# A change to a kernel

A Trainium2 kernel in Tile. Each change is traced through the code before it is run; then its result is given, and at the end why.

## The inputs

From the reference program:

~~~python
D_MODEL = 1024
BATCH = 1
SEQ = 512
DEPTH = 2
N_META = 16
CHUNK = 64
META_PAD = CHUNK - N_META
CONV_K = 4
D_FF = 2816
LRU_WIDTH = D_MODEL // 4
LRU_HEADS = 4
LRU_BLOCK = LRU_WIDTH // LRU_HEADS
LRU_C = 8.0
SSD_HEADS = 8
SSD_HEADDIM = 64
SSD_INNER = SSD_HEADS * SSD_HEADDIM
SSD_GROUPS = 2
SSD_HPG = SSD_HEADS // SSD_GROUPS
SSD_STATE = 64
SSD_CONV_DIM = SSD_INNER + 2 * SSD_GROUPS * SSD_STATE
DN_HEADS = 4
DN_DK = 64
DN_DV = 64
DN_CONV_DIM = DN_HEADS * (2 * DN_DK + DN_DV)
MIX_WIDTH = LRU_WIDTH + SSD_INNER + DN_HEADS * DN_DV
IN_SIZES = (LRU_WIDTH, LRU_WIDTH,
            SSD_INNER, SSD_CONV_DIM, SSD_HEADS,
            DN_CONV_DIM, DN_HEADS * DN_DV, DN_HEADS, DN_HEADS)
D_IN = sum(IN_SIZES)
IN_OFFSETS = [int(s) for s in np.cumsum(IN_SIZES)[:-1]]
DEEPNORM_ALPHA = (2 * DEPTH) ** 0.25
DEEPNORM_BETA = (8 * DEPTH) ** -0.25
FFN_RES = 0.5
LN_EPS = 1e-5
RMS_EPS = 1e-6
kernel_name = 'hymba_deepnorm_lru_ssd_deltanet_macaron'
F32 = jnp.float32
~~~

The reference program's inputs, by name, type and shape:

~~~text
x: float32 [1, 512, 1024]
meta: float32 [16, 1024]
ln_g: float32 [2, 3, 1024]
ln_b: float32 [2, 3, 1024]
ffn_w_gate: float32 [2, 2, 1024, 2816]
ffn_w_up: float32 [2, 2, 1024, 2816]
ffn_w_down: float32 [2, 2, 2816, 1024]
w_in: float32 [2, 1024, 2832]
lru_conv_w: float32 [2, 4, 256]
lru_conv_b: float32 [2, 256]
lru_w_a: float32 [2, 4, 64, 64]
lru_b_a: float32 [2, 256]
lru_w_x: float32 [2, 4, 64, 64]
lru_b_x: float32 [2, 256]
lru_lambda: float32 [2, 256]
ssd_conv_w: float32 [2, 4, 768]
ssd_conv_b: float32 [2, 768]
ssd_dt_bias: float32 [2, 8]
ssd_a_log: float32 [2, 8]
ssd_d: float32 [2, 8]
ssd_norm_w: float32 [2, 512]
dn_conv_w: float32 [2, 4, 768]
dn_a_log: float32 [2, 4]
dn_dt_bias: float32 [2, 4]
dn_norm_w: float32 [2, 64]
w_out: float32 [2, 1024, 1024]
~~~

## The kernel

This version passes the check below. Parts that the changes do not touch are left out, as marked.

~~~python
from contextlib import ExitStack
import concourse.bass as bass
import concourse.tile as tile
from concourse import mybir
from concourse._compat import with_exitstack
from concourse.masks import make_identity
F32 = mybir.dt.float32
F32R = mybir.dt.float32r
I32 = mybir.dt.int32
AF = mybir.ActivationFunctionType
ALU = mybir.AluOpType
AX = mybir.AxisListType
P = 128
D = 1024
KD = 8
FF = 2816
NF = 22
META = 16
NTOK = (272, 256)
ALPHA = 4.0 ** 0.25
C_FFN = 0.25 / ALPHA
C_MIX = 1.0 / ALPHA
LN_EPS = 1e-5 / (ALPHA * ALPHA)
RMS_EPS = 1e-6
HID_BUFS = 11
GROUPS = (3, 3, 3, 3, 3, 3, 2, 2)
ROW_LN_G, ROW_LN_B = 0, 48
ROW_LCW, ROW_LCB, ROW_LBA, ROW_LBX, ROW_LAM = 96, 112, 116, 120, 124
ROW_SCW, ROW_SCB, ROW_SNW, ROW_DCW, ROW_DNW = 128, 176, 188, 196, 244
NROW = 246
class Trunk:
    def __init__(self, ctx, tc, ins, out):
        self.ctx, self.tc, self.nc = ctx, tc, tc.nc
        self.ins, self.out = ins, out
        pool = lambda name, bufs, **kw: ctx.enter_context(tc.tile_pool(name=name, bufs=bufs, **kw))
        self.cp = pool("cp", 1)
        self.wr = pool("wr", 3)
        self.wh = pool("wh", 6)
        self.hp = pool("hp", 1)
        self.hid = pool("hid", HID_BUFS)
        self.wk = pool("wk", 2)
        self.mx = pool("mx", 1)
        self.ap = pool("ap", 2)
        self.dr = pool("dr", 1, space=bass.MemoryType.DRAM)
        self.psg = pool("psg", 3, space=bass.MemoryType.PSUM)
        self.psd = pool("psd", 2, space=bass.MemoryType.PSUM)
# ... lines 47 to 49 left out
    def tl(self, pool, shape, tag, dt=F32, **kw):
        self.n_alloc += 1
        return pool.tile(list(shape), dt, tag=tag, name=f"{tag}_{self.n_alloc}", **kw)
    def consts(self):
        nc, ins = self.nc, self.ins
        self.ident = self.tl(self.cp, [P, P], "ident")
        make_identity(nc, self.ident)
        self.onesd = self.tl(self.cp, [P, P], "onesd")
        nc.vector.memset(self.onesd, 1.0 / D)
        self.hh = [self.tl(self.hp, [P, KD, n], f"hh{u}", F32R) for u, n in enumerate(NTOK)]
        self.hl = [self.tl(self.hp, [P, KD, n], f"hl{u}", F32R) for u, n in enumerate(NTOK)]
        self.acc = [None, None]
        self.res = [self.tl(self.dr, [P, KD, n], f"res{u}") for u, n in enumerate(NTOK)]
        self.par = self.tl(self.cp, [P, NROW], "par")
        self.ones = self.tl(self.cp, [P, P], "ones")
        nc.gpsimd.memset(self.ones, 1.0)
        self.tri = self.tl(self.cp, [P, P], "tri")
        nc.gpsimd.affine_select(self.tri, self.ones, pattern=[[1, P]], compare_op=ALU.is_ge, fill=0.0, base=0, channel_multiplier=-1)
        self.bd = self.block_ones(64, "bd")
        self.bdtri = self.tl(self.cp, [P, P], "bdtri")
        nc.gpsimd.tensor_tensor(self.bdtri, self.tri, self.bd, ALU.mult)
        self.tri2 = self.tl(self.cp, [P, 64], "tri2")
        nc.gpsimd.tensor_tensor(self.tri2, self.bdtri[:, 0:64], self.bdtri[:, 64:128], ALU.add)
        self.eye2 = self.tl(self.cp, [P, 64], "eye2")
        nc.gpsimd.tensor_tensor(self.eye2, self.ident[:, 0:64], self.ident[:, 64:128], ALU.add)
        self.mask = []
        for k in (1, 2, 4, 8, 16, 32):
            m = self.block_ones(2 * k, f"mask{k}")
            v = m.rearrange("p (b c) -> p b c", c=2 * k)
            nc.gpsimd.memset(v[:, :, :k], 0.0)
            nc.gpsimd.affine_select(m, m, pattern=[[2 * k, P // (2 * k)], [0, 2 * k]], compare_op=ALU.is_ge, fill=0.0, base=k - 1, channel_multiplier=-1)
            self.mask.append(m)
        self.pm = self.tl(self.cp, [P, 1], "pm")
        nc.vector.tensor_reduce(self.pm, self.eye2[:, 0:META], axis=AX.X, op=ALU.add)
        self.halo = self.tl(self.cp, [P, 14, 3], "halo")
        self.lcar = self.tl(self.cp, [P, 2], "lcar")
    def block_ones(self, c, tag):
        nc = self.nc
        t = self.tl(self.cp, [P, P], tag)
        pat = [[-c, P // c], [0, c]]
        nc.gpsimd.affine_select(t, self.ones, pattern=pat, compare_op=ALU.is_ge, fill=0.0, base=0, channel_multiplier=1)
        pat = [[c, P // c], [0, c]]
        nc.gpsimd.affine_select(t, t, pattern=pat, compare_op=ALU.is_ge, fill=0.0, base=c - 1, channel_multiplier=-1)
        return t
    def load_params(self):
        nc, ins = self.nc, self.ins
# ... lines 96 to 109 left out
        for r0, src in rows:
# ... lines 111 to 128 left out
        def row(nm, n):
            t = self.tl(self.cp, [P, n], nm)
            nc.gpsimd.dma_start(t, ins[nm].rearrange("l h -> (l h)").partition_broadcast(P))
            return t
# ... lines 133 to 136 left out
        def halves(nm, n):
            r = row(nm, 2 * n)
            t = self.tl(self.cp, [P, n], nm + "_h")
            for h in range(2):
                nc.vector.tensor_copy(t[64 * h:64 * h + 64], r[64 * h:64 * h + 64].rearrange("p (n h) -> p n h", h=2)[:, :, h])
            return t
# ... lines 143 to 147 left out
    def load_gates(self, l):
        nc, ins = self.nc, self.ins
        self.wgate = self.tl(self.cp, [P, 2, 2, P], "wgate")
        nc.gpsimd.memset(self.wgate, 0.0)
        for gi, nm in enumerate(("lru_w_a", "lru_w_x")):
            for h in range(2):
                src = ins[nm][l].rearrange("(k h) i o -> h i k o", h=2)[h]
                nc.gpsimd.dma_start(self.wgate[64 * h:64 * h + 64, gi, :, 64 * h:64 * h + 64], src)
# ... lines 156 to 191 left out
    def new_acc(self, u):
        self.acc[u] = self.tl(self.ap, [P, KD, 272], "acc")[:, :, :NTOK[u]]
    def slab(self, src, ncol=P):
        nc = self.nc
        raw = self.tl(self.wr, [P, KD, P], "wr")
        srcs = src if isinstance(src, list) else [(0, src)]
        for c0, s in srcs:
            nc.sync.dma_start(raw[:, :, c0:c0 + s.shape[2]], s)
        hi = self.tl(self.wh, [P, KD, P], "wh", F32R)
        lo = self.tl(self.wh, [P, KD, P], "wl", F32R)
        nc.scalar.copy(hi[:, :, :ncol], raw[:, :, :ncol])
        nc.vector.tensor_tensor(lo[:, :, :ncol], raw[:, :, :ncol], hi[:, :, :ncol].bitcast(F32), ALU.subtract)
        return hi, lo
    def gemm(self, out, terms):
        mm = []
        for wh, wl, xh, xl in terms:
            mm.append((wh, xh))
        for wh, wl, xh, xl in terms:
            mm.append((wl, xh))
            mm.append((wh, xl))
        for i, (w, x) in enumerate(mm):
            self.nc.tensor.matmul(out, w, x, start=(i == 0), stop=(i == len(mm) - 1))
    def split(self, hi, lo, src):
        self.nc.scalar.copy(hi, src)
        self.nc.vector.tensor_tensor(lo, src, hi.bitcast(F32), ALU.subtract)
    def ffn(self, l, j, off=(0, 0)):
        nc, ins = self.nc, self.ins
        wg, wu, wd = ins["ffn_w_gate"][l, j], ins["ffn_w_up"][l, j], ins["ffn_w_down"][l, j]
        N = [n - o for n, o in zip(NTOK, off)]
        X = [[(self.hh[u][:, k, off[u]:], self.hl[u][:, k, off[u]:]) for k in range(KD)] for u in range(2)]
        slabs = {}
        def col_slab(w, nm, f):
            if (nm, f) not in slabs:
                slabs[nm, f] = self.slab(w[:, f * P:f * P + P].rearrange("(k p) c -> p k c", p=P))
            return slabs[nm, f]
        hidden = {}
        def gate_up(f, u):
# ... lines 229 to 242 left out
            hidden[f, u] = h
        def down(fs, u, first):
            n = N[u]
            for m in range(KD):
# ... lines 247 to 264 left out
        for g, ng in enumerate(GROUPS):
# ... lines 266 to 280 left out
            else:
                for u in range(2):
# ... lines 283 to 285 left out
                    yield u
    def rsqrt(self, y, v, tmp):
        nc = self.nc
        nc.vector.tensor_scalar(y.bitcast(I32), v.bitcast(I32), 1, None, ALU.logical_shift_right)
        nc.vector.tensor_scalar(y.bitcast(I32), y.bitcast(I32), -1, 0x5F3759DF, ALU.mult, ALU.add)
        for _ in range(3):
            nc.vector.tensor_tensor(tmp, y, y, ALU.mult)
            nc.vector.scalar_tensor_tensor(tmp, tmp, -0.5, v, ALU.mult, ALU.mult)
            nc.vector.scalar_tensor_tensor(y, tmp, 1.5, y, ALU.add, ALU.mult)
    def layer_norm(self, u, row, off=0, final=False, keep=False):
# ... lines 296 to 314 left out
        blocks = []
# ... lines 316 to 320 left out
        nb = len(blocks)
# ... lines 322 to 339 left out
        for m in range(KD):
            nc.vector.scalar_tensor_tensor(a[m], a[m], g[m], rp, ALU.mult, ALU.mult)
            if final:
                nc.scalar.activation(a[m], a[m], AF.Identity, bias=b[m])
                continue
            hi = self.hh[u][:, m, off:]
            nc.scalar.activation(hi, a[m], AF.Identity, bias=b[m])
            nc.vector.scalar_tensor_tensor(self.hl[u][:, m, off:], a[m], b[m], hi.bitcast(F32), ALU.add, ALU.subtract)
        if keep:
            for m in range(KD):
                nc.gpsimd.tensor_tensor(a[m], self.hh[u][:, m].bitcast(F32), self.hl[u][:, m].bitcast(F32), ALU.add)
            nc.sync.dma_start(self.res[u], self.acc[u])
    def col(self, r):
        return self.par[:, r:r + 1]
    def project(self, l, u, cols):
        w = self.ins["w_in"][l]
        srcs, c = [], 0
        for c0, n in cols:
            srcs.append((c, w[:, c0:c0 + n].rearrange("(k p) c -> p k c", p=P)))
            c += n
        hi, lo = self.slab(srcs, ncol=c)
        ps = self.tl(self.psg, [P, 512], "g")[:c, :NTOK[u]]
        self.gemm(ps, [(hi[:, k, :c], lo[:, k, :c], self.hh[u][:, k], self.hl[u][:, k]) for k in range(KD)])
        return ps
    def conv(self, u, idx, ps, wrow, kt, brow=None, dst=None):
        nc = self.nc
        n = NTOK[u]
        raw = self.tl(self.wk, [P, 3 + 272], "fh")
        if u == 0:
            nc.gpsimd.memset(raw[:, 0:3], 0.0)
        else:
            nc.gpsimd.tensor_copy(raw[:, 0:3], self.halo[:, idx])
        nc.scalar.copy(raw[:, 3:3 + n], ps)
        cv = self.tl(self.wk, [P, 272], "fs")[:, :n] if dst is None else dst
        nc.scalar.activation(cv, ps, AF.Identity, scale=self.col(wrow + 3 * kt), bias=0.0 if brow is None else self.col(brow))
        for j in (2, 1, 0):
            nc.vector.scalar_tensor_tensor(cv, raw[:, j:j + n], self.col(wrow + j * kt), cv, ALU.mult, ALU.add)
        if u == 0:
            nc.gpsimd.tensor_copy(self.halo[:, idx], raw[:, n:n + 3])
        return cv
    def silu2(self, x, n, dst=None, tag=None):
        nc = self.nc
        t = self.tl(self.wk, [P, 272], "ft")[:, :n]
        nc.scalar.activation(t, x, AF.Tanh)
        return t
    def small_times(self, l, u):
        nc = self.nc
        n = NTOK[u]
        ps = self.project(l, u, [(1792, 8), (2824, 8)])
        sm = self.tl(self.mx, [16, 272], "sm")
        nc.scalar.copy(sm[:, :n], ps)
        return sm
    def blocks(self, u):
        return [(0, META), (META, P), (META + P, P)] if u == 0 else [(0, P), (P, P)]
    def dn_project(self, l, u):
        nc = self.nc
        n = NTOK[u]
        kqs, vs = [], []
        for bi, (o, w) in enumerate(self.blocks(u)):
# ... lines 399 to 421 left out
    def dn_times(self, l, u, sm):
        nc = self.nc
        nc_ = 5 if u == 0 else 4
        T = lambda nm, **kw: self.tl(self.mx, [P, 5, 2], "dt_" + nm, **kw)[:, :nc_]
        ps = self.tl(self.psd, [P, 512], "d")
# ... lines 427 to 450 left out
        nc.vector.tensor_tensor(xa, xa, bc(self.d_dtb), ALU.add)
        g = T("g", bufs=2)
        self.softplus(g, xa, [P, nc_, 2])
        nc.vector.tensor_tensor(g, g, bc(self.d_a), ALU.mult)
        if u == 0:
            nc.vector.tensor_scalar(g[:, 0], g[:, 0], self.pm, None, ALU.mult)
        ps = self.tl(self.psd, [P, 512], "d")
        w2 = nc_ * 2
        pg = ps[:, :w2].rearrange("p (c j) -> p c j", j=2)
        pt = ps[:, 64:64 + w2].rearrange("p (c j) -> p c j", j=2)
        nc.tensor.matmul(pg, self.bdtri, g, start=True, stop=True)
        nc.tensor.matmul(pt, self.bd, g, start=True, stop=True)
        gcs, ne, dend, etot = T("gcs", bufs=2), T("ne", bufs=2), T("dend", bufs=2), T("etot", bufs=2)
        nc.vector.tensor_copy(gcs, pg)
        nc.scalar.activation(ne, pg, AF.Exp)
        nc.vector.tensor_scalar(ne, ne, -1.0, None, ALU.mult)
        nc.vector.tensor_tensor(dend, pt, gcs, ALU.subtract)
        nc.vector.tensor_scalar(dend, dend, 0.0, None, ALU.min)
        nc.scalar.activation(dend, dend, AF.Exp)
        nc.scalar.activation(etot, pt, AF.Exp)
        return dict(beta=beta, g=g, gcs=gcs, ne=ne, dend=dend, etot=etot)
    def dn_block(self, l, u, bi, kq, v, tm, ot, sq):
        nc = self.nc
        o, w = self.blocks(u)[bi]
        nch = 1 if w < P else 2
        cu = bi if (u == 0 and bi == 0) else (2 * bi - 1 if u == 0 else 2 * bi)
        units = [(p, c) for p in range(2) for c in range(nch)]
        t4 = lambda a: a[:, cu:cu + nch].rearrange("p c j -> p j c")
        H2 = lambda: self.tl(self.hid, [P, 2, 2, P], "hid")
        S1 = lambda tag, bufs: self.tl(self.mx, [P, 2, 2, 64], tag, bufs=bufs)
        gl = H2()
        pg = self.tl(self.psd, [P, 512], "d")[:, :256].rearrange("p (j c t) -> p j c t", j=2, c=2)
        for p, c in units:
            nc.vector.tensor_scalar(gl[:, p, c], self.bd, tm["g"][:, cu + c, p:p + 1], None, ALU.mult)
            nc.tensor.matmul(pg[:, p, c], gl[:, p, c], self.tri2, start=True, stop=True)
        kbd = H2()
        nc.gpsimd.memset(kbd, 0.0)
        for h in range(2):
            r = slice(64 * h, 64 * h + 64)
            nc.gpsimd.tensor_copy(kbd[r, :, :nch, 64 * h:64 * h + 64], kq[r, :, :nch, 0])
        em = S1("d_e", 2)
        eg = S1("d_eg", 1)
        V = lambda a: a[:, :, :nch]
        bc = lambda a: t4(a).unsqueeze(3).to_broadcast([P, 2, nch, 64])
        nc.vector.tensor_tensor(V(em), V(pg), bc(tm["gcs"]), ALU.subtract)
        nc.vector.tensor_scalar(V(em), V(em), 0.0, None, ALU.min)
        nc.scalar.activation(V(em), V(em), AF.Exp)
        nc.scalar.activation(V(eg), V(pg), AF.Exp)
        tri = self.tri2.unsqueeze(1).to_broadcast([P, 2, 64])
        for p in range(2):
            nc.gpsimd.tensor_tensor(em[:, p, :nch], em[:, p, :nch], tri[:, :nch], ALU.mult)
        qd = S1("d_qd", 2)
        nc.gpsimd.tensor_tensor(V(qd), kq[:, :, :nch, 1], V(eg), ALU.mult)
        pk = self.tl(self.psd, [P, 512], "d").rearrange("p (j c s t) -> p j c s t", j=2, c=2, s=2)
        for p, c in units:
            nc.tensor.matmul(pk[:, p, c], kbd[:, p, c], kq[:, p, c].rearrange("p s t -> p (s t)"), start=True, stop=True)
        at = S1("d_at", 2)
        nc.vector.tensor_tensor(V(at), pk[:, :, :nch, 1], V(em), ALU.mult)
        ss = self.tl(self.mx, [P, 4, 2, 2], "d_ss", bufs=2)
        dg = S1("d_eg", 1)
        eye = self.eye2.unsqueeze(1).to_broadcast([P, nch, 64])
        for p in range(2):
            nc.vector.tensor_tensor(dg[:, p, :nch], pk[:, p, :nch, 0], eye, ALU.mult)
        s0, cb, irk, tmp = (ss[:, i, :, :nch] for i in range(4))
        nc.vector.tensor_reduce(s0, V(dg), axis=AX.X, op=ALU.add)
        nc.vector.tensor_scalar(s0, s0, RMS_EPS, None, ALU.add)
        nc.vector.reciprocal(cb, s0)
        nc.vector.tensor_tensor(cb, cb, t4(tm["beta"]), ALU.mult)
        self.rsqrt(irk, s0, tmp)
        nc.vector.tensor_tensor(irk, irk, s0, ALU.mult)
        eb = S1("d_eg", 1)
        nc.vector.tensor_tensor(V(eb), V(em), cb.unsqueeze(3).to_broadcast([P, 2, nch, 64]), ALU.mult)
        nn = H2()
        nc.gpsimd.memset(nn, 0.0)
        for h in range(2):
            r = slice(64 * h, 64 * h + 64)
            nc.vector.tensor_tensor(nn[r, :, :nch, 64 * h:64 * h + 64], pk[r, :, :nch, 0], eb[r, :, :nch], ALU.mult)
        kd = H2()
        px = self.tl(self.psd, [P, 512], "d").rearrange("p (j c t) -> p j c t", j=2, c=2)
        for p, c in units:
            nc.tensor.transpose(px[:, p, c], kbd[:, p, c], self.ident)
        bc2 = lambda a: a.unsqueeze(3).to_broadcast([P, 2, nch, P])
        nc.vector.tensor_tensor(V(kd), V(px), bc2(t4(tm["dend"])), ALU.mult)
        vt = S1("d_vt", 2)
        px = self.tl(self.psd, [P, 512], "d")[:, :256].rearrange("p (j c t) -> p j c t", j=2, c=2)
        for p, c in units:
            for h in range(2):
                r = slice(64 * h, 64 * h + 64)
                nc.tensor.matmul(px[r, p, c], v[r, p, c], self.ident[r, r], start=True, stop=True)
        nc.vector.tensor_tensor(V(vt), V(px), irk.unsqueeze(3).to_broadcast([P, 2, nch, 64]), ALU.mult)
        def masked(m):
            t = H2()
            for p in range(2):
                nc.gpsimd.tensor_tensor(t[:, p, :nch], nn[:, p, :nch], m.unsqueeze(1).to_broadcast([P, nch, P]), ALU.mult)
            return t
        eye4 = self.ident.unsqueeze(1).to_broadcast([P, nch, P])
        x = y = None
        for lv in range(6):
            cm = masked(self.mask[lv])
            pw = self.tl(self.psd, [P, 512], "d").rearrange("p (j c t) -> p j c t", j=2, c=2)
            for p, c in units:
                nc.tensor.matmul(pw[:, p, c], cm[:, p, c], self.ident if x is None else x[:, p, c], start=True, stop=True)
            if lv < 2:
                wm = H2()
            for p in range(2):
                nc.vector.tensor_tensor(wm[:, p, :nch], eye4, pw[:, p, :nch], ALU.subtract)
            if x is None:
                x = wm
                y = H2()
                for p in range(2):
                    nc.gpsimd.tensor_tensor(y[:, p, :nch], eye4, cm[:, p, :nch], ALU.subtract)
                continue
            if lv < 5:
                px = self.tl(self.psd, [P, 512], "d").rearrange("p (j c t) -> p j c t", j=2, c=2)
                for p, c in units:
                    nc.tensor.matmul(px[:, p, c], y[:, p, c], wm[:, p, c], start=True, stop=True)
                nc.scalar.copy(V(x), V(px))
            py = self.tl(self.psd, [P, 512], "d").rearrange("p (j c t) -> p j c t", j=2, c=2)
            for p, c in units:
                nc.tensor.matmul(py[:, p, c], wm[:, p, c], y[:, p, c], start=True, stop=True)
            nc.scalar.copy(V(y), V(py))
        for c in range(nch):
            t0 = 0 if w < P else 64 * c
            tn = META if w < P else 64
            for p in range(2):
                tc_ = lambda a: a[:, cu + c, p:p + 1]
                s_old = self.dstate[p]
                ps = self.tl(self.psd, [P, 512], "d")
                r = self.tl(self.mx, [P, 64], "d_r", bufs=2)
                if s_old is None:
                    rr = vt[:, p, c]
                else:
                    nc.tensor.matmul(ps[:, 0:64], kbd[:, p, c], s_old, start=True, stop=True)
                    nc.vector.scalar_tensor_tensor(r, ps[:, 0:64], tc_(tm["ne"]), vt[:, p, c], ALU.mult, ALU.add)
                    rr = r
                nc.tensor.matmul(ps[:, 64:128], y[:, p, c], rr, start=True, stop=True)
                wv = self.tl(self.mx, [P, 64], "d_w", bufs=2)
                nc.vector.tensor_scalar(wv, ps[:, 64:128], cb[:, p, c:c + 1], None, ALU.mult)
                nc.tensor.matmul(ps[:, 128:192], kd[:, p, c], wv, start=True, stop=True)
                s_new = self.tl(self.mx, [P, 64], f"d_s{p}", bufs=3)
                if s_old is None:
                    nc.vector.tensor_copy(s_new, ps[:, 128:192])
                else:
                    nc.vector.scalar_tensor_tensor(s_new, s_old, tc_(tm["etot"]), ps[:, 128:192], ALU.mult, ALU.add)
                self.dstate[p] = s_new
                for h in range(2):
                    rs = slice(64 * h, 64 * h + 64)
                    po = ps[rs, 192:192 + tn]
                    if s_old is not None:
                        nc.tensor.matmul(po, s_old[rs], qd[rs, p, c, :tn], start=True, stop=False)
                    nc.tensor.matmul(po, wv[rs], at[rs, p, c, :tn], start=s_old is None, stop=True)
                nc.scalar.copy(ot[p][:, o + t0:o + t0 + tn], ps[:, 192:192 + tn])
        qq = S1("d_eg", 1)
        nc.scalar.activation(V(qq), kq[:, :, :nch, 1], AF.Square)
        pq = self.tl(self.psd, [P, 512], "d")
        for p in range(2):
            lh = qq[:, p, 0, :w] if w < P else qq[:, p].rearrange("p c t -> p (c t)")
            nc.tensor.matmul(pq[:w, 2 * p:2 * p + 2], lh, self.bd[:, 0:128:64], start=True, stop=True)
        nc.vector.tensor_copy(sq[:w, bi, 0], pq[:w, 0:4])
    def bcast_rows(self, u, sel):
        ps = self.tl(self.psm, [P, 512], "m")[:, :NTOK[u]]
        for bi, (o, w) in enumerate(self.blocks(u)):
            cols = sel(bi, w)
            m = P // len(cols)
            for i, c in enumerate(cols):
                self.nc.tensor.matmul(ps[m * i:m * i + m, o:o + w], c.to_broadcast([w, m]), self.ident[:w, :w], start=True, stop=True)
        return ps
    def out_split(self, u, k, o):
        n = NTOK[u]
        self.split(self.hh[u][:, k], self.hl[u][:, k], o)
    def dn_finish(self, l, u, ot, sq, gates):
        nc = self.nc
        n = NTOK[u]
        nb = len(self.blocks(u))
        po = self.tl(self.psm, [P, 512], "m")
        for p in range(2):
            q = self.tl(self.wk, [P, 272], "lq")[:, :n]
            nc.scalar.activation(q, ot[p], AF.Square)
            for bi, (o, w) in enumerate(self.blocks(u)):
                nc.tensor.matmul(po[:w, bi * 4 + 2 * p:bi * 4 + 2 * p + 2], q[:, o:o + w], self.bd[:, 0:128:64], start=True, stop=True)
        for bi, (o, w) in enumerate(self.blocks(u)):
            nc.vector.tensor_copy(sq[:w, bi, 1], po[:w, bi * 4:bi * 4 + 4])
        T = lambda i: sq[:, :nb, i]
        rq, a2, tmp = T(2), T(3), T(4)
# ... lines 635 to 647 left out
    def silu_gate(self, l, u, c0, tag):
        nc = self.nc
        n = NTOK[u]
        ps = self.project(l, u, [(c0, P)])
        t = self.tl(self.wk, [P, 272], "ft")[:, :n]
        nc.scalar.activation(t, ps, AF.Tanh, scale=0.5)
        g = self.tl(self.wk, [P, 272], tag)[:, :n]
        nc.vector.scalar_tensor_tensor(g, t, 1.0, ps, ALU.add, ALU.mult)
        return g
    def ssd_project(self, l, u, big):
        nc = self.nc
        n = NTOK[u]
        res = []
        for i, t in enumerate((4, 5, 0, 1, 2, 3)):
            ps = self.project(l, u, [(1024 + t * P, P)])
            cv = self.conv(u, t, ps, ROW_SCW + l * 24 + t, 6, ROW_SCB + l * 6 + t)
            th = self.silu2(cv, n)
            d = big[:, i, :n]
            nc.vector.scalar_tensor_tensor(d, th, 1.0, cv, ALU.add, ALU.mult)
            res.append(d)
        return res[2:], res[0], res[1]
    def ssd_times(self, l, u, sm):
        nc = self.nc
        bl = self.blocks(u)
        nb = len(bl)
        T = lambda nm, j=8, **kw: self.tl(self.mx, [P, 3, j], "st_" + nm, **kw)[:, :nb]
        ps = self.tl(self.pss, [P, 512], "s")
        x = T("x")
        nc.vector.memset(x, 0.0)
        for bi, (o, w) in enumerate(bl):
            nc.tensor.transpose(ps[:w, bi * 16:bi * 16 + 16], sm[:, o:o + w], self.ident[:16, :16])
        for bi, (o, w) in enumerate(bl):
            nc.vector.tensor_copy(x[:w, bi], ps[:w, bi * 16:bi * 16 + 8])
        bc = lambda a: a[:, 8 * l:8 * l + 8].unsqueeze(1).to_broadcast([P, nb, 8])
        nc.vector.tensor_tensor(x, x, bc(self.s_dtb), ALU.add)
        dt = T("dt", bufs=2)
        self.softplus(dt, x, [P, nb, 8])
        adt = T("adt", bufs=2)
        nc.vector.tensor_tensor(adt, dt, bc(self.s_a), ALU.mult)
        ps = self.tl(self.pss, [P, 512], "s")
        pc = ps[:, :nb * 8].rearrange("p (b h) -> p b h", h=8)
        pt = ps[:, 64:64 + nb * 8].rearrange("p (b h) -> p b h", h=8)
        nc.tensor.matmul(pc, self.tri, adt, start=True, stop=True)
        for bi, (o, w) in enumerate(bl):
            nc.tensor.matmul(pt[:, bi], self.ones[:w], adt[:w, bi], start=True, stop=True)
        cs, dtd, tot = T("cs", bufs=2), T("dtd", bufs=2), T("tot", 4, bufs=2)
        nc.vector.tensor_copy(cs, pc)
        nc.vector.tensor_tensor(dtd, pt, cs, ALU.subtract)
        nc.vector.tensor_scalar(dtd, dtd, 0.0, None, ALU.min)
        nc.scalar.activation(dtd, dtd, AF.Exp)
        nc.vector.tensor_tensor(dtd, dtd, dt, ALU.mult)
        for g in range(2):
            r = slice(64 * g, 64 * g + 64)
            nc.scalar.activation(tot[r], pt[r, :, 4 * g:4 * g + 4], AF.Exp)
        return dict(dt=dt, adt=adt, cs=cs, dtd=dtd, tot=tot)
    def ssd_block(self, l, u, bi, xs, B, C, tm):
        nc = self.nc
        o, w = self.blocks(u)[bi]
        last = u == 1 and bi == 1
        S2 = lambda tag, bufs: self.tl(self.mx, [P, 512], tag, bufs=bufs)
        px = self.tl(self.pss, [P, 512], "s")
        for j in range(4):
            nc.tensor.transpose(px[:w, j * P:j * P + P], xs[j][:, o:o + w], self.ident)
        xt, xd = S2("s_xt", 1), S2("s_xd", 1)
        hv = lambda a: a[:w].rearrange("p (h c) -> p h c", h=8)
        bc = lambda a: a[:w, bi].unsqueeze(2).to_broadcast([w, 8, 64])
        nc.vector.tensor_tensor(hv(xt), hv(px), bc(tm["dt"]), ALU.mult)
        if not last:
            nc.vector.tensor_tensor(hv(xd), hv(px), bc(tm["dtd"]), ALU.mult)
        pb = self.tl(self.pss, [P, 512], "s")
        if not last:
            nc.tensor.transpose(pb[:w, 0:P], B[:, o:o + w], self.ident)
        pb2 = [pb, self.tl(self.pss, [P, 512], "s")]
        for g in range(2):
            r = slice(64 * g, 64 * g + 64)
            nc.tensor.matmul(pb2[g][:w, P:P + w], B[r, o:o + w], C[r, o:o + w], start=True, stop=True)
        bt = self.tl(self.mx, [P, P], "s_bt", bufs=1)
        if not last:
            nc.scalar.copy(bt[:w], pb[:w, 0:P])
        sm_ = self.tl(self.mx, [P, 2, P], "s_sm", bufs=1)
        for g in range(2):
            nc.vector.tensor_tensor(sm_[:w, g, :w], pb2[g][:w, P:P + w], self.tri[:w, :w], ALU.mult)
        M = []
        ce = S2("s_ce", 1).rearrange("p (h t) -> p h t", h=4)
        for g in range(2):
            pg = self.tl(self.pss, [P, 512], "s").rearrange("p (h t) -> p h t", h=4)
            for h in range(4):
                lh = tm["adt"][:w, bi, 4 * g + h:4 * g + h + 1].to_broadcast([w, P])
                nc.tensor.matmul(pg[:, h, :w], lh, self.tri[:w, :w], start=True, stop=True)
            m = S2("s_m", 2).rearrange("p (h t) -> p h t", h=4)
            for h in range(4):
                nc.vector.tensor_scalar(m[:w, h, :w], pg[:w, h, :w], tm["cs"][:w, bi, 4 * g + h:4 * g + h + 1], 0.0, ALU.subtract, ALU.min)
            r = slice(64 * g, 64 * g + 64)
            if self.sstate is not None:
                nc.scalar.activation(ce[r, :, :w], pg[r, :, :w], AF.Exp)
            nc.scalar.activation(m[:w, :, :w], m[:w, :, :w], AF.Exp)
            nc.gpsimd.tensor_tensor(m[:w, :, :w], m[:w, :, :w], sm_[:w, g, :w].unsqueeze(1).to_broadcast([w, 4, w]), ALU.mult)
            M.append(m)
        if self.sstate is not None:
            nc.vector.tensor_tensor(ce[:, :, :w], ce[:, :, :w], C[:, o:o + w].unsqueeze(1).to_broadcast([P, 4, w]), ALU.mult)
        py2 = [self.tl(self.pss, [P, 512], "s").rearrange("p (j t) -> p j t", j=4) for _ in range(2)]
        for h in range(8):
            g, hh = divmod(h, 4)
            r = slice(64 * g, 64 * g + 64)
            dst = py2[g][64 * (h % 2):64 * (h % 2) + 64, hh // 2, :w]
            st = self.sstate
            if st is not None:
                nc.tensor.matmul(dst, st[r, hh * 64:hh * 64 + 64], ce[r, hh, :w], start=True, stop=False)
            nc.tensor.matmul(dst, xt[:w, h * 64:h * 64 + 64], M[g][:w, hh, :w], start=st is None, stop=True)
        for j in range(4):
            v = xs[j][:, o:o + w]
# ... lines 759 to 773 left out
    def ssd_finish(self, l, u, xs):
# ... lines 775 to 777 left out
        nb = len(bl)
        po = self.tl(self.psm, [P, 512], "m")
        for g in range(2):
            q = []
            for j in (2 * g, 2 * g + 1):
                t = self.tl(self.wk, [P, 272], "lq")[:, :n]
                nc.scalar.activation(t, xs[j], AF.Square)
                q.append(t)
            nc.gpsimd.tensor_tensor(q[0], q[0], q[1], ALU.add)
            for bi, (o, w) in enumerate(bl):
                nc.tensor.matmul(po[:w, bi * 2 + g:bi * 2 + g + 1], q[0][:, o:o + w], self.ones[:, 0:1], start=True, stop=True)
        sv = self.tl(self.mx, [P, 3, 3, 2], "s_sv", bufs=2)
        v, y, tmp = (sv[:, i, :nb] for i in range(3))
        nc.vector.memset(v, 1.0)
        for bi, (o, w) in enumerate(bl):
            nc.vector.tensor_scalar(v[:w, bi], po[:w, bi * 2:bi * 2 + 2], 0.25 / 256, RMS_EPS, ALU.mult, ALU.add)
        self.rsqrt(y, v, tmp)
        for g in range(2):
            rb = self.bcast_rows(u, lambda bi, w: [sv[:w, 1, bi, g:g + 1]])
            for j in (2 * g, 2 * g + 1):
                nc.vector.scalar_tensor_tensor(xs[j], xs[j], self.col(ROW_SNW + 4 * l + j), rb, ALU.mult, ALU.mult)
                self.out_split(u, 2 + j, xs[j])
    def lru(self, l, u):
        nc = self.nc
        n = NTOK[u]
        L = lambda tag: self.tl(self.wk if tag[0] == "l" and tag[1] != "_" else self.mx, [P, 272], tag)[:, :n]
        hs = []
        for k in range(2):
            ps = self.project(l, u, [(k * P, P)])
            uc = L("l_u")
            self.conv(u, 6 + k, ps, ROW_LCW + l * 8 + k, 2, ROW_LCB + l * 2 + k, dst=uc)
            gt = []
            for gi, row in ((0, ROW_LBA), (1, ROW_LBX)):
                pg = self.tl(self.psm, [P, 512], "m")[:, :n]
                nc.tensor.matmul(pg, self.wgate[:, gi, k], uc, start=True, stop=True)
                e = L(("ls", "ls2")[gi])
                nc.vector.tensor_scalar(e, pg, self.col(row + 2 * l + k), -87.0, ALU.add, ALU.max)
                nc.scalar.activation(e, e, AF.Exp, scale=-1.0)
                nc.vector.tensor_scalar(e, e, 1.0, None, ALU.add)
                nc.vector.reciprocal(e, e)
                gt.append(e)
            r, i = gt
            nc.gpsimd.tensor_tensor(i, i, uc, ALU.mult)
            c8 = self.c8[:, 2 * l + k:2 * l + k + 1]
            a, th = L("lq"), L("l_t")
            nc.scalar.activation(a, r, AF.Exp, scale=c8)
            nc.scalar.activation(th, r, AF.Tanh, scale=c8)
            nc.gpsimd.tensor_tensor(r, a, a, ALU.mult)
            nc.vector.scalar_tensor_tensor(r, r, 1.0, th, ALU.add, ALU.mult)
            nc.vector.tensor_scalar(r, r, -1.0, 1e-37, ALU.mult, ALU.max)
            self.rsqrt(th, r, uc)
            nc.gpsimd.tensor_tensor(r, r, th, ALU.mult)
            nc.gpsimd.tensor_tensor(i, i, r, ALU.mult)
            h = self.tl(self.mx, [P, 272], "l_h", bufs=4)[:, :n]
            nc.vector.tensor_tensor_scan(h, a, i, 0.0 if u == 0 else self.lcar[:, k:k + 1], ALU.mult, ALU.add)
            if u == 0:
                nc.gpsimd.tensor_copy(self.lcar[:, k:k + 1], h[:, n - 1:n])
            hs.append(h)
        return hs
    def lru_finish(self, l, u, hs):
        nc = self.nc
# ... lines 839 to 849 left out
    def mixer(self, l):
# ... lines 851 to 855 left out
        for u in range(2):
            n = NTOK[u]
            sm = self.small_times(l, u)
            kqs, vs = self.dn_project(l, u)
            tm = self.dn_times(l, u, sm)
            big = self.tl(self.ap, [P, KD, 272], "acc")
            ot = [big[:, 6 + p, :n] for p in range(2)]
            sq = self.tl(self.mx, [P, 3, 5, 4], "d_sq", bufs=2)
            nc.vector.memset(sq, 1.0)
            for bi in range(len(self.blocks(u))):
                self.dn_block(l, u, bi, kqs[bi], vs[bi], tm, ot, sq)
            xs, B, C = self.ssd_project(l, u, big)
            ts = self.ssd_times(l, u, sm)
            for bi in range(len(self.blocks(u))):
                self.ssd_block(l, u, bi, xs, B, C, ts)
            hs = self.lru(l, u)
            st.append((ot, sq, xs, hs))
        for u in range(2):
            ot, sq, xs, hs = st[u]
            self.lru_finish(l, u, hs)
            gates = [self.silu_gate(l, u, 2568 + p * P, "fh") for p in range(2)]
            for j in range(4):
                z = self.silu_gate(l, u, 512 + j * P, "fs")
                nc.gpsimd.tensor_tensor(xs[j], xs[j], z, ALU.mult)
            for k in range(2):
                self.out_split(u, k, hs[k])
            self.dn_finish(l, u, ot, sq, gates)
            self.ssd_finish(l, u, xs)
    def mix_out(self, l, u, off=0):
        nc = self.nc
        n = NTOK[u] - off
        w = self.ins["w_out"][l]
        self.new_acc(u)
        nc.sync.dma_start(self.acc[u], self.res[u])
        for m in range(KD):
            hi, lo = self.slab(w[:, m * P:m * P + P].rearrange("(k p) c -> p k c", p=P))
            ps = self.tl(self.psg, [P, 512], "g")[:, :n]
            self.gemm(ps, [(hi[:, k], lo[:, k], self.hh[u][:, k, off:], self.hl[u][:, k, off:]) for k in range(KD)])
            a = self.acc[u][:, m, off:]
            nc.vector.scalar_tensor_tensor(a, ps, C_MIX, a, ALU.mult, ALU.add)
    def store(self, u):
        nc = self.nc
        off = META if u == 0 else 0
        for b in range(2):
            o = self.tl(self.wr, [P, KD, P], "wr")
            for q in range(2):
                ps = self.tl(self.pss, [P, 512], "s")
                for k in range(4):
                    nc.tensor.transpose(ps[:, k * P:k * P + P], self.acc[u][:, q * 4 + k, off + b * P:off + b * P + P], self.ident)
                nc.vector.tensor_copy(o[:, q * 4:q * 4 + 4, :], ps.rearrange("p (k c) -> p k c", k=4))
            r0 = u * 256 + b * P
            nc.sync.dma_start(self.out[0, r0:r0 + P, :], o.rearrange("p k c -> p (k c)"))
# ... lines 908 to 948 left out
_INS = ['x', 'meta', 'ln_g', 'ln_b', 'ffn_w_gate', 'ffn_w_up', 'ffn_w_down', 'w_in',
# ... lines 950 to 952 left out
def kernel(**inputs):
# ... lines 954 to 960 left out
    for name in _INS:
        a = _np.ascontiguousarray(inputs[name])
        arrays[f"in_{name}_dram"] = a
        ins[name] = nc.dram_tensor(f"in_{name}_dram", a.shape, _mybir.dt.from_np(a.dtype), kind="ExternalInput").ap()
    out = nc.dram_tensor("out_0_dram", (1, 512, D), _mybir.dt.float32, kind="ExternalOutput").ap()
# ... lines 966 to 970 left out
~~~

## The check

Each version is built for the chip and then run in the instruction-level simulator with its race detector on. The run must end, and the outputs must be finite and agree with the reference within bounds. A version can fail by a data race, a semaphore race, a deadlock, NaN or inf, wrong values, a read of memory that it has not written, or a refusal by the build. The simulator fills memory that was never written with NaN and refuses most reads of bytes that still belong to an earlier tile. Tile gives a tile its slot at its first write; tiles of one tag take their slots in the order in which the code first writes them, while other ready work may be reordered; a deadlock over slots is found when the kernel is built. The race detector takes semaphore waits and drains, with what follows from them, as order. Queue order serves between TensorE's matmuls and transposes, except in the row-tile case below; on another engine it does not order a compute instruction's write after an earlier compute instruction's read, whatever the distance. It also counts as data races, when nothing orders them, two engines on one PSUM bank and 32-partition quadrant, reads included; two matmuls from different row tiles of one tiling mode into one bank and quadrant; and two Pool instructions in which different Q7 cores both read or both write the same 16 partitions, the cores being counted from each operand's start partition. A wait on an engine's compute instruction covers its earlier compute instructions. Most reads of SBUF or PSUM bytes last written under another tensor's name are refused, padding included.

## Change 1, to the kernel above

~~~diff
--- before.py
+++ after.py
@@ -73,7 +73,8 @@
         self.eye2 = self.tl(self.cp, [P, 64], "eye2")
         nc.gpsimd.tensor_tensor(self.eye2, self.ident[:, 0:64], self.ident[:, 64:128], ALU.add)
         self.mask = []
-        for k in (1, 2, 4, 8, 16, 32):
+        self.bd16 = self.block_ones(16, "bd16")
+        for k in (16, 32):
             m = self.block_ones(2 * k, f"mask{k}")
             v = m.rearrange("p (b c) -> p b c", c=2 * k)
             nc.gpsimd.memset(v[:, :, :k], 0.0)
@@ -361,7 +362,7 @@
         ps = self.tl(self.psg, [P, 512], "g")[:c, :NTOK[u]]
         self.gemm(ps, [(hi[:, k, :c], lo[:, k, :c], self.hh[u][:, k], self.hl[u][:, k]) for k in range(KD)])
         return ps
-    def conv(self, u, idx, ps, wrow, kt, brow=None, dst=None):
+    def conv(self, u, idx, ps, wrow, kt, brow=None):
         nc = self.nc
         n = NTOK[u]
         raw = self.tl(self.wk, [P, 3 + 272], "fh")
@@ -370,7 +371,7 @@
         else:
             nc.gpsimd.tensor_copy(raw[:, 0:3], self.halo[:, idx])
         nc.scalar.copy(raw[:, 3:3 + n], ps)
-        cv = self.tl(self.wk, [P, 272], "fs")[:, :n] if dst is None else dst
+        cv = self.tl(self.wk, [P, 272], "fs")[:, :n]
         nc.scalar.activation(cv, ps, AF.Identity, scale=self.col(wrow + 3 * kt), bias=0.0 if brow is None else self.col(brow))
         for j in (2, 1, 0):
             nc.vector.scalar_tensor_tensor(cv, raw[:, j:j + n], self.col(wrow + j * kt), cv, ALU.mult, ALU.add)
@@ -469,12 +470,14 @@
         nc.scalar.activation(dend, dend, AF.Exp)
         nc.scalar.activation(etot, pt, AF.Exp)
         return dict(beta=beta, g=g, gcs=gcs, ne=ne, dend=dend, etot=etot)
-    def dn_block(self, l, u, bi, kq, v, tm, ot, sq):
-        nc = self.nc
+    def dn_units(self, u, bi):
         o, w = self.blocks(u)[bi]
         nch = 1 if w < P else 2
         cu = bi if (u == 0 and bi == 0) else (2 * bi - 1 if u == 0 else 2 * bi)
-        units = [(p, c) for p in range(2) for c in range(nch)]
+        return o, w, nch, cu, [(p, c) for p in range(2) for c in range(nch)], 16 * cu
+    def dn_pre(self, u, bi, kq, tm, sq):
+        nc = self.nc
+        o, w, nch, cu, units, q0 = self.dn_units(u, bi)
         t4 = lambda a: a[:, cu:cu + nch].rearrange("p c j -> p j c")
         H2 = lambda: self.tl(self.hid, [P, 2, 2, P], "hid")
         S1 = lambda tag, bufs: self.tl(self.mx, [P, 2, 2, 64], tag, bufs=bufs)
@@ -488,7 +491,7 @@
         for h in range(2):
             r = slice(64 * h, 64 * h + 64)
             nc.gpsimd.tensor_copy(kbd[r, :, :nch, 64 * h:64 * h + 64], kq[r, :, :nch, 0])
-        em = S1("d_e", 2)
+        em = S1("d_e", 1)
         eg = S1("d_eg", 1)
         V = lambda a: a[:, :, :nch]
         bc = lambda a: t4(a).unsqueeze(3).to_broadcast([P, 2, nch, 64])
@@ -499,14 +502,14 @@
         tri = self.tri2.unsqueeze(1).to_broadcast([P, 2, 64])
         for p in range(2):
             nc.gpsimd.tensor_tensor(em[:, p, :nch], em[:, p, :nch], tri[:, :nch], ALU.mult)
-        qd = S1("d_qd", 2)
+        qd = S1("d_qd", 3)
         nc.gpsimd.tensor_tensor(V(qd), kq[:, :, :nch, 1], V(eg), ALU.mult)
         pk = self.tl(self.psd, [P, 512], "d").rearrange("p (j c s t) -> p j c s t", j=2, c=2, s=2)
         for p, c in units:
             nc.tensor.matmul(pk[:, p, c], kbd[:, p, c], kq[:, p, c].rearrange("p s t -> p (s t)"), start=True, stop=True)
-        at = S1("d_at", 2)
+        at = S1("d_at", 3)
         nc.vector.tensor_tensor(V(at), pk[:, :, :nch, 1], V(em), ALU.mult)
-        ss = self.tl(self.mx, [P, 4, 2, 2], "d_ss", bufs=2)
+        ss = self.tl(self.mx, [P, 4, 2, 2], "d_ss", bufs=4)
         dg = S1("d_eg", 1)
         eye = self.eye2.unsqueeze(1).to_broadcast([P, nch, 64])
         for p in range(2):
@@ -516,51 +519,97 @@
         nc.vector.tensor_scalar(s0, s0, RMS_EPS, None, ALU.add)
         nc.vector.reciprocal(cb, s0)
         nc.vector.tensor_tensor(cb, cb, t4(tm["beta"]), ALU.mult)
+        nc.vector.tensor_scalar(tmp, cb, -1.0, None, ALU.mult)
+        eb = S1("d_eg", 1)
+        nc.vector.tensor_tensor(V(eb), V(em), tmp.unsqueeze(3).to_broadcast([P, 2, nch, 64]), ALU.mult)
+        nn = S1("d_n", 4)
+        nc.vector.tensor_tensor(V(nn), pk[:, :, :nch, 0], V(eb), ALU.mult)
         self.rsqrt(irk, s0, tmp)
         nc.vector.tensor_tensor(irk, irk, s0, ALU.mult)
-        eb = S1("d_eg", 1)
-        nc.vector.tensor_tensor(V(eb), V(em), cb.unsqueeze(3).to_broadcast([P, 2, nch, 64]), ALU.mult)
-        nn = H2()
-        nc.gpsimd.memset(nn, 0.0)
+        qq = S1("d_eg", 1)
+        nc.scalar.activation(V(qq), kq[:, :, :nch, 1], AF.Square)
+        pq = self.tl(self.psd, [P, 512], "d")
+        for p in range(2):
+            lh = qq[:, p, 0, :w] if w < P else qq[:, p].rearrange("p c t -> p (c t)")
+            nc.tensor.matmul(pq[:w, 2 * p:2 * p + 2], lh, self.bd[:, 0:128:64], start=True, stop=True)
+        nc.vector.tensor_copy(sq[:w, bi, 0], pq[:w, 0:4])
+        dn = self.tl(self.dr, [2, 16448], "d_nd", bufs=2)
         for h in range(2):
-            r = slice(64 * h, 64 * h + 64)
-            nc.vector.tensor_tensor(nn[r, :, :nch, 64 * h:64 * h + 64], pk[r, :, :nch, 0], eb[r, :, :nch], ALU.mult)
+            dst = dn[h, :16384].rearrange("(a j c t) -> a j c t", j=2, c=2, t=64)
+            nc.sync.dma_start(dst[:, :, :nch], nn[64 * h:64 * h + 64, :, :nch])
+        src = dn.rearrange("h (b x) -> (h b) x", b=4)[:, :4096].rearrange("q (j y t) -> q j y t", y=4, t=64)[:, :, :, :16]
+        for k, (p, c) in enumerate(units):
+            nc.sync.dma_start(self.dgat[q0 + 8 * k:q0 + 8 * k + 8].rearrange("q (j i) -> q j i", i=16), src[:, :, 2 * p + c])
+        return dict(kbd=kbd, qd=qd, at=at, nn=nn, cb=cb, irk=irk)
+    def dn_solve(self, u):
+        nc = self.nc
+        nq = 80 if u == 0 else 64
+        g = self.dgat[:nq].rearrange("q (j i) -> q j i", i=16)
+        xy = self.tl(self.hid, [P, 2, 16, 16], "hid")
+        y = xy[:nq, 1]
+        nc.gpsimd.memset(y, 0.0)
+        nc.gpsimd.memset(xy[:nq, 1].rearrange("q j i -> q (j i)")[:, 0:256:17], 1.0)
+        t = self.tl(self.mx, [P, 256], "d_n", bufs=4)
+        for i in range(1, 16):
+            v = t[:nq, :i * i].rearrange("q (r j) -> q r j", j=i)
+            nc.vector.tensor_tensor(v, y[:, :i, :i], g[:, :i, i].unsqueeze(1).to_broadcast([nq, i, i]), ALU.mult)
+            nc.vector.tensor_reduce(y[:, :i, i:i + 1], v, axis=AX.X, op=ALU.add)
+        nc.vector.tensor_copy(xy[:nq, 0].rearrange("q i j -> q j i"), y)
+        dx = self.tl(self.dr, [2, 80, 256], "d_xd", bufs=2)
+        nc.sync.dma_start(dx[:, :nq].rearrange("x q f -> q x f"), xy[:nq].rearrange("q x j i -> q x (j i)"))
+        return dx
+    def dn_post(self, u, bi, v, tm, ot, pre, dx):
+        nc = self.nc
+        o, w, nch, cu, units, q0 = self.dn_units(u, bi)
+        t4 = lambda a: a[:, cu:cu + nch].rearrange("p c j -> p j c")
+        H2 = lambda: self.tl(self.hid, [P, 2, 2, P], "hid")
+        V = lambda a: a[:, :, :nch]
+        kbd, qd, at, nn, cb, irk = (pre[k] for k in ("kbd", "qd", "at", "nn", "cb", "irk"))
+        tx = self.tl(self.mx, [P, 2, 4, 16], "d_tx", bufs=2)
+        nu = len(units)
+        for k in range(2):
+            src = dx[k, q0:q0 + 8 * nu].rearrange("(y q) (j i) -> (q j) y i", q=8, i=16)
+            nc.sync.dma_start(tx[:, k, :nu], src)
+        xy = []
+        bd16 = self.bd16.rearrange("p (b i) -> p b i", i=16)
+        for k in range(2):
+            t = H2()
+            for p in range(2):
+                e = nc.gpsimd if k else nc.vector
+                e.tensor_tensor(
+                    t[:, p, :nch].rearrange("p c (b i) -> p c b i", i=16),
+                    tx[:, k, p * nch:p * nch + nch].unsqueeze(2).to_broadcast([P, nch, 8, 16]),
+                    bd16.unsqueeze(1).to_broadcast([P, nch, 8, 16]), ALU.mult)
+            xy.append(t)
+        x, y = xy
         kd = H2()
         px = self.tl(self.psd, [P, 512], "d").rearrange("p (j c t) -> p j c t", j=2, c=2)
         for p, c in units:
             nc.tensor.transpose(px[:, p, c], kbd[:, p, c], self.ident)
         bc2 = lambda a: a.unsqueeze(3).to_broadcast([P, 2, nch, P])
         nc.vector.tensor_tensor(V(kd), V(px), bc2(t4(tm["dend"])), ALU.mult)
-        vt = S1("d_vt", 2)
+        vt = self.tl(self.mx, [P, 2, 2, 64], "d_vt", bufs=2)
         px = self.tl(self.psd, [P, 512], "d")[:, :256].rearrange("p (j c t) -> p j c t", j=2, c=2)
         for p, c in units:
             for h in range(2):
                 r = slice(64 * h, 64 * h + 64)
                 nc.tensor.matmul(px[r, p, c], v[r, p, c], self.ident[r, r], start=True, stop=True)
         nc.vector.tensor_tensor(V(vt), V(px), irk.unsqueeze(3).to_broadcast([P, 2, nch, 64]), ALU.mult)
-        def masked(m):
-            t = H2()
+        eye4 = self.ident.unsqueeze(1).to_broadcast([P, nch, P])
+        wm = H2()
+        for lv in range(2):
+            cm = H2()
             for p in range(2):
-                nc.gpsimd.tensor_tensor(t[:, p, :nch], nn[:, p, :nch], m.unsqueeze(1).to_broadcast([P, nch, P]), ALU.mult)
-            return t
-        eye4 = self.ident.unsqueeze(1).to_broadcast([P, nch, P])
-        x = y = None
-        for lv in range(6):
-            cm = masked(self.mask[lv])
+                nc.gpsimd.tensor_tensor(
+                    cm[:, p, :nch].rearrange("p c (h t) -> p c h t", h=2),
+                    nn[:, p, :nch].unsqueeze(2).to_broadcast([P, nch, 2, 64]),
+                    self.mask[lv].rearrange("p (h t) -> p h t", h=2).unsqueeze(1).to_broadcast([P, nch, 2, 64]), ALU.mult)
             pw = self.tl(self.psd, [P, 512], "d").rearrange("p (j c t) -> p j c t", j=2, c=2)
             for p, c in units:
-                nc.tensor.matmul(pw[:, p, c], cm[:, p, c], self.ident if x is None else x[:, p, c], start=True, stop=True)
-            if lv < 2:
-                wm = H2()
+                nc.tensor.matmul(pw[:, p, c], cm[:, p, c], x[:, p, c], start=True, stop=True)
             for p in range(2):
-                nc.vector.tensor_tensor(wm[:, p, :nch], eye4, pw[:, p, :nch], ALU.subtract)
-            if x is None:
-                x = wm
-                y = H2()
-                for p in range(2):
-                    nc.gpsimd.tensor_tensor(y[:, p, :nch], eye4, cm[:, p, :nch], ALU.subtract)
-                continue
-            if lv < 5:
+                nc.vector.tensor_tensor(wm[:, p, :nch], eye4, pw[:, p, :nch], ALU.add)
+            if lv == 0:
                 px = self.tl(self.psd, [P, 512], "d").rearrange("p (j c t) -> p j c t", j=2, c=2)
                 for p, c in units:
                     nc.tensor.matmul(px[:, p, c], y[:, p, c], wm[:, p, c], start=True, stop=True)
@@ -600,13 +649,6 @@
                         nc.tensor.matmul(po, s_old[rs], qd[rs, p, c, :tn], start=True, stop=False)
                     nc.tensor.matmul(po, wv[rs], at[rs, p, c, :tn], start=s_old is None, stop=True)
                 nc.scalar.copy(ot[p][:, o + t0:o + t0 + tn], ps[:, 192:192 + tn])
-        qq = S1("d_eg", 1)
-        nc.scalar.activation(V(qq), kq[:, :, :nch, 1], AF.Square)
-        pq = self.tl(self.psd, [P, 512], "d")
-        for p in range(2):
-            lh = qq[:, p, 0, :w] if w < P else qq[:, p].rearrange("p c t -> p (c t)")
-            nc.tensor.matmul(pq[:w, 2 * p:2 * p + 2], lh, self.bd[:, 0:128:64], start=True, stop=True)
-        nc.vector.tensor_copy(sq[:w, bi, 0], pq[:w, 0:4])
     def bcast_rows(self, u, sel):
         ps = self.tl(self.psm, [P, 512], "m")[:, :NTOK[u]]
         for bi, (o, w) in enumerate(self.blocks(u)):
@@ -708,7 +750,7 @@
         px = self.tl(self.pss, [P, 512], "s")
         for j in range(4):
             nc.tensor.transpose(px[:w, j * P:j * P + P], xs[j][:, o:o + w], self.ident)
-        xt, xd = S2("s_xt", 1), S2("s_xd", 1)
+        xt, xd = S2("s_2", 4), S2("s_2", 4)
         hv = lambda a: a[:w].rearrange("p (h c) -> p h c", h=8)
         bc = lambda a: a[:w, bi].unsqueeze(2).to_broadcast([w, 8, 64])
         nc.vector.tensor_tensor(hv(xt), hv(px), bc(tm["dt"]), ALU.mult)
@@ -728,13 +770,13 @@
         for g in range(2):
             nc.vector.tensor_tensor(sm_[:w, g, :w], pb2[g][:w, P:P + w], self.tri[:w, :w], ALU.mult)
         M = []
-        ce = S2("s_ce", 1).rearrange("p (h t) -> p h t", h=4)
+        ce = S2("s_2", 4).rearrange("p (h t) -> p h t", h=4)
         for g in range(2):
             pg = self.tl(self.pss, [P, 512], "s").rearrange("p (h t) -> p h t", h=4)
             for h in range(4):
                 lh = tm["adt"][:w, bi, 4 * g + h:4 * g + h + 1].to_broadcast([w, P])
                 nc.tensor.matmul(pg[:, h, :w], lh, self.tri[:w, :w], start=True, stop=True)
-            m = S2("s_m", 2).rearrange("p (h t) -> p h t", h=4)
+            m = S2("s_2", 4).rearrange("p (h t) -> p h t", h=4)
             for h in range(4):
                 nc.vector.tensor_scalar(m[:w, h, :w], pg[:w, h, :w], tm["cs"][:w, bi, 4 * g + h:4 * g + h + 1], 0.0, ALU.subtract, ALU.min)
             r = slice(64 * g, 64 * g + 64)
@@ -800,12 +842,11 @@
     def lru(self, l, u):
         nc = self.nc
         n = NTOK[u]
-        L = lambda tag: self.tl(self.wk if tag[0] == "l" and tag[1] != "_" else self.mx, [P, 272], tag)[:, :n]
+        L = lambda tag: self.tl(self.wk, [P, 272], tag)[:, :n]
         hs = []
         for k in range(2):
             ps = self.project(l, u, [(k * P, P)])
-            uc = L("l_u")
-            self.conv(u, 6 + k, ps, ROW_LCW + l * 8 + k, 2, ROW_LCB + l * 2 + k, dst=uc)
+            uc = self.conv(u, 6 + k, ps, ROW_LCW + l * 8 + k, 2, ROW_LCB + l * 2 + k)
             gt = []
             for gi, row in ((0, ROW_LBA), (1, ROW_LBX)):
                 pg = self.tl(self.psm, [P, 512], "m")[:, :n]
@@ -819,7 +860,7 @@
             r, i = gt
             nc.gpsimd.tensor_tensor(i, i, uc, ALU.mult)
             c8 = self.c8[:, 2 * l + k:2 * l + k + 1]
-            a, th = L("lq"), L("l_t")
+            a, th = L("lq"), L("ft")
             nc.scalar.activation(a, r, AF.Exp, scale=c8)
             nc.scalar.activation(th, r, AF.Tanh, scale=c8)
             nc.gpsimd.tensor_tensor(r, a, a, ALU.mult)
@@ -862,8 +903,12 @@
             ot = [big[:, 6 + p, :n] for p in range(2)]
             sq = self.tl(self.mx, [P, 3, 5, 4], "d_sq", bufs=2)
             nc.vector.memset(sq, 1.0)
-            for bi in range(len(self.blocks(u))):
-                self.dn_block(l, u, bi, kqs[bi], vs[bi], tm, ot, sq)
+            self.dgat = self.tl(self.mx, [P, 256], "d_n", bufs=4)
+            nb = len(self.blocks(u))
+            pre = [self.dn_pre(u, bi, kqs[bi], tm, sq) for bi in range(nb)]
+            dx = self.dn_solve(u)
+            for bi in range(nb):
+                self.dn_post(u, bi, vs[bi], tm, ot, pre[bi], dx)
             xs, B, C = self.ssd_project(l, u, big)
             ts = self.ssd_times(l, u, sm)
             for bi in range(len(self.blocks(u))):
~~~

### Trace

1. Hunks in order.
 - `consts`: adds `bd16`; masks are cut from six to `k` in (16, 32).
 - `conv`: loses `dst`; `cv` is always `wk` tag "fs".
 - `dn_block` becomes `dn_units`, `dn_pre`, `dn_solve` and `dn_post`, with `q0 = 16*cu`.
 - Bufs in `dn_pre`: "d_e" 2 to 1, "d_qd" and "d_at" 2 to 3, "d_ss" 2 to 4.
 - `nn` leaves tag "hid" for `mx` tag "d_n", bufs 4, negated and compact. The `qq`/`pq` block moves up.
 - New DRAM tiles "d_nd" and "d_xd"; gather DMAs go into `self.dgat`.
 - `dn_solve`: `xy` in "hid", `t` in "d_n".
 - `dn_post`: `tx`, block-diagonal `x` and `y`, two levels.
 - `ssd_block`: `xt`, `xd`, `ce` and both `m` share "s_2", bufs 4.
 - `lru`: `uc` comes from `conv`, `th` uses "ft".
 - `mixer`: allocates `dgat` in "d_n" and runs all pre, one solve, all post.

2. Masks. The removed masks 1, 2, 4 and 8 were read only in the old level loop. The new loop takes `self.mask[0]` (k=16) and `self.mask[1]` (k=32) for `lv` 0 and 1. `bd16` is written by `block_ones` from `self.ones`, which precedes it. This closes.

3. Does the diagonal gather index correctly? `dn` is [2, 16448]; row a of a half starts at 256a. The view splits 16448 into 4 parts of 4112 = 16*256 + 16, so part b starts at row 16b, column 16b. `[:, :4096]` as (j 16, y 4, t 64), with t cut to 16, is the 16x16 diagonal block for unit y = 2p+c. The last part reaches at most 12336 + 15*256 + 3*64 + 15 = 16383. For the short block only c=0 is written, and only y = 0 and 2 are read. Every byte read is written under `dn`'s name.

4. Rows of `dgat`. For u=0, cu is 0, 1, 3, so q0 is 0, 16, 48. With 2, 4 and 4 units of 8 rows, rows 0-15, 16-47 and 48-79 are filled; `nq = 80` matches. For u=1, q0 is 0 and 32, filling 64 rows. No unwritten row is read.

5. The solve. At i=1, `v` is [nq,1,1], from `y[:, :1, :1]` (one) and `g[:, :1, 1]`. At i=8 it is [nq,8,8]. At i=15, `v` takes 225 of 256 columns, and column 15 of `y` is written from columns 0-14, which the memsets and earlier trips set. `y` was zeroed and its diagonal, step 17, set to one. With `nn` negated, the recurrence is y[r,i] = sum over j of y[r,j] g[j,i], which gives the inverse of (I + N). The signs agree with `eye4 + pw` later. Every trip uses both `t` and `g`, so `t` and `dgat` are live together through i=15.

6. Slots of "d_n" in `mx`, bufs 4. `blocks(0)` returns three blocks. First writes in code order for u=0 are:
 - `nn` of block 0, by the vector multiply in `dn_pre`;
 - `dgat`, by the first gather DMA of block 0;
 - `nn` of block 1;
 - `nn` of block 2;
 - `t`, by the tensor_tensor at i=1 in `dn_solve`.
 These are five tiles for four slots. Which of the first four can be released before `t` is written?

7. `dgat` cannot: `g[:, :i, i]` is read in every trip, up to i=15, beside `t`. Each `nn` was read by its store to `dn`, but is read again in `dn_post`: `nn[:, p, :nch].unsqueeze(2)...` as the source of `cm`, at both levels. Tile's release waits on all accessors, so `nn` of block 0 is held until the `lv = 1` mask product of `dn_post(0)`.

8. Can that mask product run ahead of the solve? Its inputs are only `nn` and `self.mask`, so by data alone the first might. Its output `cm` is a "hid" tile. Code order of "hid" first writes after the pre stage is: `xy` in the solve, then `x`, `y`, `kd`, the first `cm`, `wm`, the second `cm`. The first `cm` may not take a slot before `x` and `y`. `x` is written from `tx`; `tx` is loaded from `dx`; `dx` is stored from `xy`. The half `xy[:nq, 0]` copies the finished `y`, and `y` comes from the reductions of `t`.

9. The level-1 `cm` is later still: it follows `wm`, which is `eye4 + pw`, and `pw` is a matmul with `x`. So the chain is: `t` waits for a "d_n" slot; the earliest release is `nn` of block 0; that needs both `cm` products; these come after `x`; `x` needs `t`. The other two `nn` are released later still. The cycle closes without use of an unseen line.

10. Could u=1 rescue it? It has two blocks: `dgat`, two `nn` and `t` make four and fit. But u=0 runs first in `for u in range(2)`, so u=1 is not reached by this tag beforehand.

11. "s_2" also has four slots for up to five tiles: `xt`, `xd`, `m` of g=0, `ce`, `m` of g=1. Must the second `m` wait for itself? The first `m` is last read by the y matmuls for h 0-3, which read `xt`, `ce` and that `m`, not the second. `ce` needs exps from both `pg`, neither of which reads the second `m`. So by data alone the first `m` can be released, subject to "s" PSUM slots whose count is left out. The tail of `ssd_block` that would read `xd` is also left out. By data alone no cycle is shown here.

12. "d_eg" with one slot: `eg` ends at `qd`, `dg` at the `s0` reduction, `eb` at `nn`, `qq` at the `pq` matmuls. They are sequential and close. `tmp` holds -cb and is read for `eb` before `rsqrt` overwrites it; this is a tracked write after read on one engine.

13. `lru`: `uc` in "fs" stays live through `i*uc`, then serves as scratch in `rsqrt(th, r, uc)`. The next `conv` takes the other of two slots. `th` in "ft" is written after `c8` is ready. Both close.

14. Legality and space. GpSimd operands in the new code are all SBUF (`tx`, `bd16`, `nn`, masks, `xy`), which respects the Trainium skill's PSUM page on Pool having no PSUM access. The DMAs use SBUF and DRAM only, with partitions in dim 0. Space: "d_n", "d_qd", "d_at", "d_tx" and "d_ss" add about 7.1 KiB per partition, while masks, "s_2", "d_e", "l_u" and "l_t" give back about 6.6 KiB. The total cannot be formed from the printed lines.

15. Weighing. Indices, signs and operands close. One fault is certain on every schedule: for u=0, tag "d_n" must hold five overlapping tiles in four slots, and the only releases lie behind the tile that waits. The forecast is a deadlock over slots, found while the kernel is built, before any value is computed.

Verdict before the run: it deadlocks (chance of passing: 5 in 100).

### Result

The version deadlocked.

~~~text
DeadlockException: Deadlock detected!
Tile d_sq_2807_18677 (needed by I-18678, InstMemset from kernel.py::905) is waiting for a slot of tag 'd_sq' of pool 'mx' (bufs=2); all of that tag's slots are held by d_sq_1077_6776, d_sq_746_5178.
Tile s_sv_3402_21673 (needed by I-21674, InstMemset from kernel.py::833) is waiting for a slot of tag 's_sv' of pool 'mx' (bufs=2); all of that tag's slots are held by s_sv_1341_8174, s_sv_1402_8578.
Tile wgate_2733_18289 (needed by I-18290, InstMemset from kernel.py::152) is waiting for a slot of tag 'wgate' of pool 'cp' (bufs=1); all of that tag's slots are held by wgate_672_4790.
Tile smd_1062_6720 (needed by I-6721, InstTensorCopy from kernel.py::439) is waiting for a slot of tag 'smd' of pool 'mx' (bufs=2); all of that tag's slots are held by smd_1060_6714, smd_1061_6717.
Tile d_n_794_5383 (needed by I-5384, InstTensorTensor from kernel.py::555) is waiting for a slot of tag 'd_n' of pool 'mx' (bufs=4); all of that tag's slots are held by d_n_747_5180, d_n_759_5217, d_n_774_5284, d_n_789_5353.
Tile s_2_961_6149 (needed by I-6150, InstTensorScalarPtr from kernel.py::781) is waiting for a slot of tag 's_2' of pool 'mx' (bufs=4); all of that tag's slots are held by s_2_951_6116, s_2_952_6117, s_2_957_6130, s_2_959_6136.
Tile fh_1206_7405 (needed by I-7406, InstTensorCopy from kernel.py::372) is waiting for a slot of tag 'fh' of pool 'wk' (bufs=2); all of that tag's slots are held by fh_1192_7321, fh_1199_7363.
Tile fs_1193_7324 (needed by I-7325, InstActivation from kernel.py::375) is waiting for a slot of tag 'fs' of pool 'wk' (bufs=2); all of that tag's slots are held by fs_1179_7240, fs_1186_7282.
Tile lv_2080_13470 (needed by I-13471, InstMemset from kernel.py::325) is waiting for a slot of tag 'lv' of pool 'wk' (bufs=2); all of that tag's slots are held by lv_1449_8910, lv_1495_9258.
[cut]
~~~

## Trying a fix

Steps 6 to 9 found the d_n cycle: d_n_794 is t; the holders are dgat (747) and three nn (759, 774, 789). The s_2 line is not covered. Counting allocations, s_2_951, 952, 957 and 959 are xt, xd, ce and m for g=0 of the second ssd_block at u=0; s_2_961 is m for g=1, the fifth. Tile serializes two engines' reads of one PSUM bank within a tile: the exp of the second pg into ce waits for the VectorE reads of that pg that write that m, and the y matmuls that would free the first m need ce. The merge into four slots set this off. A repair can supply a fifth place in each case. Tag "hid" has 11 slots of at least 2 KiB, so t and ce fit there without more SBUF. The message is cut, so other waiters are unseen.

~~~diff
--- before.py
+++ after.py
@@ -550,5 +550,5 @@
         nc.gpsimd.memset(y, 0.0)
         nc.gpsimd.memset(xy[:nq, 1].rearrange("q j i -> q (j i)")[:, 0:256:17], 1.0)
-        t = self.tl(self.mx, [P, 256], "d_n", bufs=4)
+        t = self.tl(self.hid, [P, 256], "hid")
         for i in range(1, 16):
             v = t[:nq, :i * i].rearrange("q (r j) -> q r j", j=i)
@@ -771,5 +771,5 @@
             nc.vector.tensor_tensor(sm_[:w, g, :w], pb2[g][:w, P:P + w], self.tri[:w, :w], ALU.mult)
         M = []
-        ce = S2("s_2", 4).rearrange("p (h t) -> p h t", h=4)
+        ce = self.tl(self.hid, [P, 512], "hid").rearrange("p (h t) -> p h t", h=4)
         for g in range(2):
             pg = self.tl(self.pss, [P, 512], "s").rearrange("p (h t) -> p h t", h=4)
~~~

Tag d_n then holds dgat and three nn; s_2 holds xt, xd and two m. In "hid", three kbd, xy, t, x, y, kd, wm and two cm make at most 11, and ce comes after dn_post in code order, so no wait points forward. No SBUF is added. The remaining risks are the change's own untested space total, the DRAM gathers, a waiter in the cut part, and the unexplained fs_1193. Chance of passing: 77 in 100.

The patched version passed the check.

The run confirms that both moves together end the deadlock; the patched version was not run on a chip. It does not show that `ce` had to move: that half was not run alone. The patch cures the d_n cycle. In return, `ce` can take its "hid" slot only after the "hid" tiles of `dn_post` have taken theirs. Five "d_n" slots could serve instead, space permitting.

## Why change 1 failed

By the stated check, a tile takes its slot at its first write, and tiles of one tag take theirs in code order. By the trace's step 7, a slot is free only after the holder's last access. Before the change, `nn` was a "hid" tile with eleven slots, and neither `dgat` nor `t` existed.

For "s_2", the old tags gave `xt`, `xd` and `ce` one slot each and `m` two, five in all. Four made a cycle of its own: the exp of the second `pg` into `ce` waits for the VectorE reads of that bank that write the second `m`, while the first `m` is held for y matmuls that need `ce`.

On a chip. The build stops while the instructions are being ordered, so no program exists and nothing reaches a chip.

The trace in hindsight. The forecast was right, by the right cause. Steps 6 to 9 decided it, and they hold.

Step 11 left "s_2" open: "subject to "s" PSUM slots whose count is left out". The message shows that tag waiting too, and the printed lines make it a cycle of its own; the patched version relieves both tags at once, so its pass does not tell them apart. Step 14's space total also rested on left-out lines; the patched version adds no slot to the change, and its pass shows that the total fits.

To carry over. When per-block work is split into all-pre, one solve and all-post, count for the largest block count every tile of a tag that stays live across the solve, plus the solve's own scratch, against that tag's `bufs`. Then follow whether every holder's last access depends on the waiting tile. Where tags are merged, compare the new slot count with the sum of the old ones.
